# A change to a kernel

A Trainium2 kernel in raw Bass. Each change is traced through the code before it is run; then its result is given, and at the end why.

## The inputs

From the reference program:

~~~python
D_MODEL = 1024
BATCH = 1
SEQ = 512
DEPTH = 2
CHUNK = 64
N_META = 16
D_FF = 2816
N_BRANCH = 3
BRANCH_W = 512
RW_HEADS = 8
RW_HEAD = 64
RW_LORA_W = 64
RW_LORA_A = 64
RW_LORA_G = 128
RW_COLS = 3 * BRANCH_W + RW_LORA_W + RW_LORA_A + RW_LORA_G
RW_GN_EPS = 64e-5
ML_HEADS = 4
ML_HEAD = 128
ML_CONV = 4
ML_CHUNK = 64
ML_COLS = 4 * BRANCH_W + 2 * ML_HEADS
DSA_HEADS = 8
DSA_HEAD = 64
DSA_LATENT = 128
IDX_HEADS = 8
IDX_HEAD = 64
TOPK_MAX = 256
QBLOCK = 128
DSA_COLS = BRANCH_W + DSA_LATENT + IDX_HEADS * IDX_HEAD + IDX_HEAD + IDX_HEADS
GATE_COLS = N_BRANCH * D_MODEL
N_IN = RW_COLS + ML_COLS + DSA_COLS + GATE_COLS
NORM_EPS = 1e-6
kernel_name = "hybrid_rwkv7_mlstm_dsa_macaron_encoder"
_drawn_inputs = setup_inputs
def setup_inputs(seed: int = 0) -> dict:
    key = jax.random.key(seed)
    ks = iter(jax.random.split(key, 32))
    f32 = jnp.float32
    def nrm(shape, scale):
        return jax.random.normal(next(ks), shape, f32) * scale
    return {
        "x": nrm((BATCH, SEQ, D_MODEL), 1.0),
        "meta_tokens": nrm((N_META, D_MODEL), 1.0),
        "norm_gain": 1.0 + nrm((DEPTH, 6, D_MODEL), 0.02),
        "ffn_w_in": nrm((DEPTH, 2, D_MODEL, 2 * D_FF), D_MODEL ** -0.5),
        "ffn_w_out": nrm((DEPTH, 2, D_FF, D_MODEL), D_FF ** -0.5),
        "w_in": nrm((DEPTH, D_MODEL, N_IN), D_MODEL ** -0.5),
        "rw_mu": jax.random.uniform(next(ks), (DEPTH, RW_COLS), f32),
        "rw_w0": jnp.linspace(-6.5, -1.5, BRANCH_W, dtype=f32) + nrm((DEPTH, BRANCH_W), 0.1),
        "rw_w_up": nrm((DEPTH, RW_LORA_W, BRANCH_W), RW_LORA_W ** -0.5),
        "rw_a0": nrm((DEPTH, BRANCH_W), 0.1),
        "rw_a_up": nrm((DEPTH, RW_LORA_A, BRANCH_W), RW_LORA_A ** -0.5),
        "rw_g_up": nrm((DEPTH, RW_LORA_G, BRANCH_W), RW_LORA_G ** -0.5),
        "rw_k_k": 0.85 + nrm((DEPTH, BRANCH_W), 0.02),
        "rw_k_a": 1.0 + nrm((DEPTH, BRANCH_W), 0.02),
        "rw_r_k": nrm((DEPTH, RW_HEADS, RW_HEAD), 0.1),
        "rw_gn_gain": 1.0 + nrm((DEPTH, BRANCH_W), 0.02),
        "rw_gn_bias": nrm((DEPTH, BRANCH_W), 0.02),
        "ml_conv_w": nrm((DEPTH, ML_CONV, 2 * BRANCH_W), ML_CONV ** -0.5),
        "ml_conv_b": nrm((DEPTH, 2 * BRANCH_W), 0.02),
        "ml_i_bias": nrm((DEPTH, ML_HEADS), 0.1),
        "ml_f_bias": jnp.linspace(3.0, 6.0, ML_HEADS, dtype=f32) + nrm((DEPTH, ML_HEADS), 0.1),
        "ml_norm_gain": 1.0 + nrm((DEPTH, BRANCH_W), 0.02),
        "dsa_kv_norm": 1.0 + nrm((DEPTH, DSA_LATENT), 0.02),
        "dsa_w_uk": nrm((DEPTH, DSA_HEADS, DSA_HEAD, DSA_LATENT), DSA_HEAD ** -0.5),
        "dsa_w_uv": nrm((DEPTH, DSA_HEADS, DSA_LATENT, DSA_HEAD), DSA_LATENT ** -0.5),
        "w_branch": nrm((DEPTH, N_BRANCH, BRANCH_W, D_MODEL), BRANCH_W ** -0.5),
        "w_out": nrm((DEPTH, D_MODEL, D_MODEL), D_MODEL ** -0.5),
    }
def setup_inputs(seed=0):
    import zlib
    import numpy as np
    out = dict(_drawn_inputs(seed))
    spreads = {}
    factors = {'rw_k_k': 3.073,
     'rw_gn_gain': 2.938,
     'ml_conv_b': 2.812,
     'ml_i_bias': 64.0,
     'ml_norm_gain': 2.836,
     'dsa_kv_norm': 3.766}
    for name, (base, spread) in spreads.items():
        noise = np.random.default_rng([zlib.crc32(name.encode()), seed]).standard_normal(out[name].shape)
        drawn = base * np.exp(spread * noise) if base else spread * noise
        out[name] = __import__('jax').numpy.asarray(drawn.astype(out[name].dtype))
    for name, factor in factors.items():
        out[name] = (out[name] * factor).astype(out[name].dtype)
    return out
~~~

## The kernel

This version passes the check below. Parts that the changes do not touch are left out, as marked.

~~~python
import math
from contextlib import ExitStack
import numpy as np
import concourse.bass as bass
from concourse import mybir
F32 = mybir.dt.float32
F32R = mybir.dt.float32r
ALU = mybir.AluOpType
ACT = mybir.ActivationFunctionType
AX = mybir.AxisListType.X
ds = bass.ds
P = 128
D_MODEL, SEQ, N_META, DEPTH, D_FF = 1024, 512, 16, 2, 2816
T = SEQ + N_META
H2 = T // 2
KD = D_MODEL // P
# ... lines 17 to 23 left out
N_IN = C_GATE + 3 * D_MODEL
EPS = 1e-6
# ... lines 26 to 34 left out
    0, 48, 80, 88, 102, 106, 110, 114, 118, 122, 126, 130, 134)
G_END = 135
T_R, T_K, T_V, T_WA, T_G = 0, 4, 8, 12, 13
T_MQ, T_MK, T_MV, T_MO = 14, 18, 22, 26
# ... lines 39 to 44 stand in the diff
    def __init__(self, t0):
        self.t0 = t0
        self.a, self.n = (2, H2) if t0 == 0 else (1, T - t0)
    def span(self, a):
# ... lines 49 to 52 left out
class Chain:
    def __init__(self, eng, s):
        self.eng, self.s, self.n, self.base = eng, s, 0, 0
    def __call__(self, ins):
        self.n += 1
        ins.then_inc(self.s, 1)
# ... lines 59 to 66 left out
def build_program(nc, x, meta_tokens, norm_gain, ffn_w_in, ffn_w_out, w_in, rw_mu, rw_w0, rw_w_up,
# ... lines 68 to 71 left out
    with ctx:
# ... lines 73 to 77 left out
        def S(name):
            if name not in named:
                if len(named) == len(signals):
                    signals.append(sem(f"signal{len(signals)}"))
                named[name] = signals[len(named)]
            return named[name]
# ... lines 84 to 86 left out
        PS = ctx.enter_context(nc.psum_tensor("PS", [P, 8, 512], F32))
        h = sb(ctx, "h", [P, KD, T])
        fo = sb(ctx, "fo", [P, KD, T])
        uh = sb(ctx, "u_high", [P, KD, T], F32R)
        ul = sb(ctx, "u_low", [P, KD, T], F32R)
        ssq = nc.alloc_sbuf_tensor_at("ssq", [P, 3, T], F32, offset=nc.sbuf_base - 3 * T * 4)
        ident = sb(ctx, "ident", [P, P])
        ones = sb(ctx, "ones", [P, P])
# ... lines 95 to 101 left out
        dve_own, act_own, pool_own, pe_own = sem("dve_own"), sem("act_own"), sem("pool_own"), sem("pe_own")
# ... lines 103 to 109 left out
        def exact(dst, wh, wl, xh, xl, first, final):
            nc.tensor.matmul(dst, wh, xh, start=first, stop=False)
# ... lines 112 to 121 left out
        def token_sums(src, weights, nw):
            for m in range(4):
                for j, (t0, n) in enumerate(ST_):
                    c = 4 * nw * j + nw * m
                    last = nc.tensor.matmul(PS[0:n, 0, c:c + nw], src(m)[:, t0:t0 + n], weights, start=True, stop=True)
            return last
        def token_sums_out(rq, nw, a, b, op0, op1):
            c = 4 * nw * (len(ST_) - 1)
            n = ST_[-1][1]
            nc.vector.tensor_scalar(rq[:, 0:c], PS[:, 0, 0:c], a, b, op0, op1)
            return nc.vector.tensor_scalar(rq[0:n, c:c + 4 * nw], PS[0:n, 0, c:c + 4 * nw], a, b, op0, op1)
        def token_spread(lhs, m):
# ... lines 134 to 139 stand in the diff
            return ap.rearrange("p (a n) -> p a n", a=2)
        class Params:
            def __init__(self, st):
                self.pa = sb(st, "pa", [P, P])
                self.pb = sb(st, "pb", [P, P])
            def load(self, sp, l):
# ... lines 146 to 152 left out
                for src in (rw_mu, rw_w0, rw_a0, rw_k_k, rw_k_a, None, rw_gn_gain, rw_gn_bias,
                            ml_norm_gain, dsa_kv_norm):
                    if src is None:
# ... lines 156 to 159 left out
                    n = src.shape[-1] // P
                    sp.dma_start(pb[at:at + n, :], src[ds(l, 1)].rearrange("a (k p) -> (a k) p", p=P)
# ... lines 162 to 164 left out
            def turn(self, pe, bank):
                pe.wait_ge(S("params_come"), 13 * 16)
                nc.tensor.transpose(bank[:, 0:G_MU], self.pa[0:G_MU, :], ident[0:G_MU, 0:G_MU])
                n = G_END - G_MU
                nc.tensor.transpose(bank[:, G_MU:G_END], self.pb[0:n, :], ident[0:n, 0:n]
                                    ).then_inc(S("params_turned"), 1)
            def out(self, v, bank):
                v.wait_ge(S("params_turned"), 1)
                nc.vector.tensor_copy(prm[:], bank[:, 0:G_END]).then_inc(S("params"), 1)
        def phase_start(st):
            xt = sb(st, "xt", [P, 5, D_MODEL])
            firstp = Params(st)
            with nc.Block() as block:
# ... lines 178 to 183 left out
                @block.gpsimd
                def _(g):
                    own = Chain(g, pool_own)
                    own(g.memset(ident[:], 0.0))
                    own(g.affine_select(out=ident[:], in_=ident[:], compare_op=ALU.not_equal, fill=1.0,
                                        base=0, pattern=[[-1, P]], channel_multiplier=1))
                    g.sem_inc(S("ident"), 1)
                    g.memset(ones[:], 1.0)
                    own(g.memset(half_ones[:], 0.0))
                    for b in (0, 64):
                        own(g.memset(half_ones[b:b + 64, b:b + 64], 1.0))
                        own(g.tensor_copy(eye2[b:b + 64, :], ident[b:b + 64, b:b + 64]))
                    own(g.memset(pairmask[:], 1.0))
                    for b in (0, 64):
                        v = pairmask[b:b + 64]
# ... lines 199 to 205 left out
                    for kind, (value, step, base) in enumerate(
# ... lines 207 to 216 left out
                def _(pe):
                    pe.wait_ge(S("ident"), 1)
                    for j, (t0, n) in enumerate(QT):
                        pe.wait_ge(S(f"tokens_come{j}"), 16)
                        for q in range(2):
                            if j >= 4:
                                pe.wait_ge(S("h_out"), 2 * (j - 4) + q + 1)
                            for f in range(4):
                                c = (4 * q + f) * P
                                last = nc.tensor.transpose(PS[:, 2 * (j % 4) + q, f * P:f * P + n],
                                                           xt[0:n, j, c:c + P], ident[0:n, 0:n])
# ... lines 228 to 233 stand in the diff
                    nc.vector.memset(ssq[:], 0.0).then_inc(dve_own, 1)
                    for j, (t0, n) in enumerate(QT):
                        for q in range(2):
                            v.wait_ge(S("turned"), 2 * j + q + 1)
                            nc.vector.tensor_copy(h[:, 4 * q:4 * q + 4, t0:t0 + n], PS[:, 2 * (j % 4) + q].rearrange(
                                "p (f n) -> p f n", n=P)[:, :, 0:n]).then_inc(S("h_out"), 1)
                    firstp.out(v, PS[:, 2])
        class Lead:
            def __init__(self, st, ring, pre, banks, later):
# ... lines 243 to 249 stand in the diff
                return prm[:, self.pre + k:self.pre + k + 1]
            def root(self, act, x):
                act.wait_ge(S("recip"), x + 1)
                nc.scalar.activation(self.rq[:, x], self.rq[:, x], ACT.Sqrt).then_inc(S("rsqrt"), 1)
            def scalar(self, act, between=None):
                nc.scalar.activation(self.rq[:, 0], ones[:, 0:8], ACT.Sqrt).then_inc(S("table"), 1)
# ... lines 256 to 260 left out
                for k in range(KD):
                    act.wait_ge(S("h_new"), k + 1)
                    if self.later:
                        nc.scalar.activation(uh[:, k], h[:, k], ACT.Copy, scale=self.gain(k)).then_inc(S("u_high"), 1)
                    if k >= 2:
                        act.wait_ge(S("h_summed"), k - 1)
                    nc.scalar.activation(self.ring[k % 2], h[:, k], ACT.Square).then_inc(S("squares"), 1)
# ... lines 268 to 272 left out
                else:
                    self.root(act, 1)
                    for k in range(KD):
                        act.wait_ge(S("normed"), k + 1)
# ... lines 277 to 287 stand in the diff
                    last = nc.tensor.matmul(self.spread[:, t0:t0 + n],
                                            self.rq[0:n, x, j:j + 1].broadcast_to([n, P]), ident[0:n, 0:n],
                                            start=True, stop=True)
                last.then_inc(S("spread"), 1)
            def occupy(self, pe, count):
# ... lines 293 to 307 stand in the diff
                    last = nc.tensor.matmul(self.wide_sums[:, a], ones[:], self.ring[k % 2][:, a * H2:(a + 1) * H2],
                                            start=k == 0, stop=k == KD - 1)
                last.then_inc(S("h_summed"), 1)
            def factor(self, v, own, x):
# ... lines 312 to 319 stand in the diff
                own = Chain(v, S("norm_own"))
                v.wait_ge(S("table"), 1)
                own(nc.vector.memset(self.rq[:], 1.0))
                v.wait_ge(S("summed"), 1)
                self.factor(v, own, 0)
                v.wait_ge(S("spread"), 1)
                def low(k):
                    v.wait_ge(S("u_high"), k + 1)
                    nc.vector.scalar_tensor_tensor(out=ul[:, k], in0=h[:, k], scalar=self.gain(k),
                                                   in1=uh[:, k].bitcast(F32), op0=ALU.mult, op1=ALU.subtract
# ... lines 330 to 338 stand in the diff
                    low(KD - 1)
                v.wait_ge(S("h_summed"), KD)
                if self.later:
                    own(nc.vector.tensor_scalar(halves(rs[:]), self.wide_sums, 1.0 / D_MODEL, EPS, ALU.mult, ALU.add))
# ... lines 343 to 347 left out
                def subtract(k):
                    v.wait_ge(S("u_high"), k + 1)
                    nc.vector.tensor_tensor(ul[:, k], self.ring[k % 4], uh[:, k].bitcast(F32), ALU.subtract
                                            ).then_inc(S("u_low"), 1)
                for k in range(KD):
                    if k >= 4:
                        v.wait_ge(S("u_low"), k - 3)
                    nc.vector.scalar_tensor_tensor(out=self.ring[k % 4], in0=h[:, k], scalar=self.gain(k),
# ... lines 356 to 360 left out
        def phase_post_norm(st):
            lead = Lead(st, None, None, (4, 6, 0), False)
            with nc.Block() as block:
                @block.scalar
                def _(act):
                    lead.scalar(act)
                @block.tensor
                def _(pe):
                    lead.tensor_post(pe)
                @block.vector
                def _(v):
                    lead.vector(v)
        class Out:
# ... lines 374 to 379 left out
            def put(self, act, m, ready):
# ... lines 381 to 385 left out
                if m >= 2:
                    act.wait_ge(S("added"), max(1, m - 2))
                nc.scalar.activation(cut.of(ssq[:, m % 2]), ps, ACT.Square).then_inc(S("out_squares"), 1)
                nc.scalar.activation(cut.of(fo[:, m]), ps, ACT.Copy, scale=self.gs[:, m:m + 1]
                                     ).then_inc(S("out_put"), 1)
            def add(self, v):
                for m in range(1, KD - 1):
                    v.wait_ge(S("out_squares"), m + 1)
                    if m == 1 and self.cut.t0:
                        nc.vector.memset(ssq[:, 1:3, 0:self.cut.t0], 0.0)
                    if m > 1:
                        v.wait_ge(S("added"), m - 1)
                    t = slice(self.cut.t0, T)
                    nc.vector.tensor_tensor(ssq[:, 2, t], ssq[:, 2, t] if m > 1 else ssq[:, 0, t], ssq[:, m % 2, t],
                                            ALU.add).then_inc(S("added"), 1)
        def phase_ffn(hh, hl, l, which, pre, gain, cut):
            with ExitStack() as st:
# ... lines 403 to 412 left out
                first = [(t, k0) for k0 in (0, 4) for t in range(2)] + [(t, k0) for t in (2, 3) for k0 in (0, 4)]
                out = Out(st, gain, 0.5, S("unit_done"), cut)
                lead = Lead(st, [hid[:, 0], hid[:, 1]], pre, (4, 6, 0), True)
                nextp = Params(st) if which and l + 1 < DEPTH else None
                with nc.Block() as block:
                    @block.sync
                    def _(sp):
                        def load(n, r, src):
                            sp.wait_ge(S("split"), n + 1)
                            sp.sem_inc(S("asked"), 1)
                            sp.dma_start(W[:, r, 0:src.shape[1]], src).then_inc(landed[r], 16)
                        sp.sem_inc(S("split"), R)
                        for n, (t, k0) in enumerate(first):
                            load(n, n % R, wi[:, k0:k0 + 4, t // 2 * P + t % 2 * D_FF:t // 2 * P + t % 2 * D_FF + P])
                        if nextp:
                            nextp.load(sp, l + 1)
# ... lines 429 to 449 left out
                    def _(pe):
# ... lines 451 to 464 left out
                        lead.tensor_post(pe)
                        for k in range(KD):
# ... lines 467 to 472 left out
                            lead.tensor_square(pe, k)
# ... lines 474 to 480 left out
                        for u in range(NOUT):
                            m, (k0, nk) = u // len(PARTS), PARTS[u % len(PARTS)]
                            pe.wait_ge(S("split"), NIN + u + 1 + R)
                            if k0 == 0:
                                if m < 4:
                                    pe.wait_ge(dve_evac, 2 * KF + m + 1)
                                else:
                                    pe.wait_ge(S("out_put"), m - 3)
# ... lines 489 to 492 left out
                                    half = cut.span(a)
                                    last = exact(PS[:, 2 * (m % 4) + a, 0:cut.n], WH[:, u % R, k - k0], WL[:, u % R, k - k0],
                                                 hh[:, k, half], hl[:, k, half], k == 0, k == KF - 1)
                            last.then_inc(S("unit_done"), 1)
# ... lines 497 to 505 stand in the diff
                            act.wait_ge(landed[r], 16 * turn + 16)
                            act.wait_ge(S("unit_done"), n + 1)
                            act.sem_inc(S("act_passed"), 1)
                            nc.scalar.activation(WH[:, r, 0:nk], W[:, r, 0:nk], ACT.Copy).then_inc(S("high"), 1)
# ... lines 510 to 515 left out
                        lead.scalar(act, first_high)
# ... lines 517 to 535 left out
                    def _(v):
                        lead.vector(v)
# ... lines 538 to 563 left out
                        out.add(v)
                        if nextp:
                            v.wait_ge(S("gs"), 1)
                            nextp.out(v, PS[:, 0])
# ... lines 568 to 571 left out
        def phase_merge(gates, vg, y_of, mh, ml, ring, l, gain, cut, st):
            R = 4
            W, WH, WL = ring
# ... lines 575 to 590 left out
            at_unit = {u: i for i, u in enumerate(units)}
# ... lines 592 to 596 left out
            with nc.Block() as block:
                @block.sync
                def _(sp):
                    for u, (kind, s, m, k0) in enumerate(units):
# ... lines 601 to 604 left out
                        src = (wb[:, 4 * s:4 * s + 4, m * P:(m + 1) * P] if kind == "b" else
                               wo[:, k0:k0 + 4, m * P:(m + 1) * P] if kind == "o" else
                               wv[:, k0:k0 + 4, C_GATE + s * D_MODEL + m * P:C_GATE + s * D_MODEL + (m + 1) * P])
                        sp.dma_start(W[:, u % R], src).then_inc(landed[u % R], 16)
# ... lines 609 to 650 left out
                def _(pe):
                    for u, (kind, s, m, k0) in enumerate(units):
# ... lines 653 to 663 left out
                        else:
                            if k0 == 0:
# ... lines 666 to 669 left out
                                else:
                                    pe.wait_ge(S("out_put"), m - 3)
                            dst, x, high_, low_, nk = PS[:, 2 * (m % 4):2 * (m % 4) + cut.a, 0:cut.n], k0, mh, ml, KD
                        for j in range(4):
                            if kind == "b" and m == 0:
                                pe.wait_ge(S("y_low"), 4 * s + j + 1)
                            if kind == "o" and m == 0:
                                pe.wait_ge(S("mixture"), k0 + j + 1)
                            for a in range(cut.a):
                                half = cut.span(a)
# ... lines 680 to 687 stand in the diff
                    own = Chain(v, dve_own)
                    tt = nc.vector.tensor_tensor
                    def y_low(s):
                        for k in range(4):
# ... lines 692 to 699 left out
                    for s in (1, 2):
                        y_low(s)
                        for m in range(KD):
# ... lines 703 to 713 left out
                            own(tt(x, x, part[:, q % 2, cut.t0:T], ALU.add))
# ... lines 715 to 717 left out
                    out.add(v)
        def phase_end(st):
            ot = sb(st, "ot", [P, 4, D_MODEL])
# ... lines 721 to 745 left out
        def phase_rwkv(pj, pj_dsa, tok, y_of, l, st):
            s1, s2, s3, s4 = (sb(st, f"rw_s{i}", [P, 4, T]) for i in range(4))
            gup = sb(st, "gup", [P, BW])
            rq = sb(st, "rw_rq", [P, 8 * len(ST_)])
# ... lines 750 to 753 left out
            wide = sb(early, "wide", [P, 4, len(ST_), P])
            def widen(wide, name):
                for m in range(4):
                    nc.vector.tensor_copy(
                        wide[:, m].rearrange("p j (b n) -> p j b n", b=2),
                        rq[:].rearrange("p (j c) -> p j c", c=8)[:, :, 2 * m:2 * m + 2].unsqueeze(3)
                        .broadcast_to([P, len(ST_), 2, 64])).then_inc(S(name), 1)
# ... lines 761 to 773 left out
            raw = fo[:, 0:4]
            RAW = 4
            lead = Lead(early, [s4[:, i] for i in range(4)], G_NORM + 2 * KD, (0, 2, 1), False)
# ... lines 777 to 794 left out
            with nc.Block() as block:
                @block.sync
                def _(sp):
                    for u in range(dense.RING):
                        dense.load(sp, u)
                    for dst, src in ((lora[0:64], rw_w_up), (lora[64:P], rw_a_up), (gup[:], rw_g_up)):
                        sp.dma_start(dst, src[ds(l, 1)].rearrange("a k n -> (a k) n")).then_inc(loaded, 16)
# ... lines 802 to 814 left out
                def _(v):
                    own = Chain(v, dve_own)
                    nc.vector.tensor_scalar(omm[:], prm[:, G_MU:G_MU + 14], -1.0, 1.0, ALU.mult, ALU.add
                                            ).then_inc(S("omm"), 1)
                    own(nc.vector.tensor_scalar(omka[:], prm[:, G_KA:G_KA + 4], -1.0, 1.0, ALU.mult, ALU.add))
                    lead.vector(v)
                    own(nc.vector.memset(rq[:], 1.0))
                    def mix(i):
                        t = ORDER[i]
                        v.wait_ge(S("d_out"), i + 1)
                        own(nc.vector.scalar_tensor_tensor(
                            out=pj[:, t, 1:T], in0=raw[:, i % RAW, 0:T - 1], scalar=col(G_MU, t), in1=pj[:, t, 1:T],
                            op0=ALU.mult, op1=ALU.add))
# ... lines 828 to 837 left out
                    own(nc.vector.tensor_tensor_scan(fl(s2[:]), fl(s3[:]), fl(s1[:]), 0.0, ALU.mult, ALU.add))
# ... lines 839 to 842 left out
                    own(token_sums_out(rq, 2, 1e-24, 0.0, ALU.max, ALU.add))
                    nc.vector.reciprocal(rq[:], rq[:]).then_inc(S("kappa_recip"), 1)
# ... lines 845 to 853 left out
                    for m in range(4):
                        own(nc.vector.tensor_scalar(s4[:, m], a_[:, m], col(G_KA, m), omka[:, m:m + 1],
                                                    ALU.mult, ALU.add))
# ... lines 857 to 873 left out
                def _(act):
# ... lines 875 to 880 left out
                    def decay(dst, src, scale):
                        nc.scalar.activation(dst, src, ACT.Exp, scale=scale).then_inc(S("decays"), 1)
                    act.wait_ge(S("omm"), 1)
                    lead.scalar(act, lambda act, k: dense.after(act, 0 if k is None else 4, False)
# ... lines 885 to 922 left out
                    nc.scalar.activation(rq[:], rq[:], ACT.Sqrt).then_inc(S("kappa_rsqrt"), 1)
# ... lines 924 to 931 left out
                def _(pe):
# ... lines 933 to 940 left out
                    def spread_out(m):
# ... lines 942 to 944 left out
                        for j, (t0, n) in enumerate(ST_):
# ... lines 946 to 950 left out
                    lead.tensor_post(pe)
                    for k in range(KD):
                        lead.tensor_square(pe, k)
                    lead.spread_out(pe, 1)
                    lead.occupy(pe, 8)
# ... lines 956 to 976 left out
                    for j, (t0, n) in enumerate(QT):
# ... lines 978 to 1007 left out
            with nc.Block() as block:
                @block.vector
                def _(v):
                    own = Chain(v, dve_own)
                    tt = nc.vector.tensor_tensor
                    def add_inputs(p, c):
# ... lines 1014 to 1016 left out
                        tt(state[:], sps, nn[:, c], ALU.add).then_inc(S("state"), 1)
                    nc.vector.memset(state[:], 0.0).then_inc(S("state"), 1)
                    for g in range(NG):
# ... lines 1020 to 1027 left out
                        own(tt(za[:], sg[:, s, :, 0], eye2[:].unsqueeze(1).broadcast_to([P, GC, 64]), ALU.add))
# ... lines 1029 to 1035 left out
                        own(tt(zb[:], zps, za[:], ALU.add))
# ... lines 1037 to 1040 left out
                        tt(za[:], zps, zb[:], ALU.add).then_inc(S("powers"), 1)
                        v.wait_ge(S("last_factor"), g + 1)
                        tt(zb[:], zps, za[:], ALU.add).then_inc(S("inverse"), 1)
# ... lines 1044 to 1052 left out
                        for c in range(GC):
                            tt(qp[:, c].rearrange("p (a t) -> p a t", a=4), zps[:, c].rearrange("p (a t) -> p a t", a=4),
                               tokens(r_, g, c), ALU.add)
                        v.wait_ge(S("decayed"), GC * (g + 1))
                        own(tt(mm[:].rearrange("p c a n -> p c (a n)"), mm[:].rearrange("p c a n -> p c (a n)"),
                               PS[:, 0:GC, 0:256], ALU.add))
# ... lines 1059 to 1062 left out
                def _(act):
                    copy = lambda dst, src: nc.scalar.activation(dst, src, ACT.Copy)
# ... lines 1065 to 1098 left out
                def _(pe):
                    def both(dst, lhs, rhs, start=True, stop=True):
                        for sl in PAR:
                            last = nc.tensor.matmul(dst(sl), lhs(sl), rhs(sl), start=start, stop=stop,
                                                    skip_group_check=True)
# ... lines 1104 to 1119 left out
                    for g in range(NG):
# ... lines 1121 to 1134 left out
                        for c in range(GC):
                            whole = lambda t, sl: t[sl, GC * g + c].rearrange("p a t -> p (a t)")
                            for k, src in enumerate((p_c, v_c, bt_c, ct_c)):
                                last = both(lambda sl: tps[sl, c, k], lambda sl: whole(src, sl), lambda sl: eye2[sl])
# ... lines 1139 to 1196 left out
            with nc.Block() as block:
# ... lines 1198 to 1201 left out
                def _(v):
                    own = Chain(v, dve_own)
# ... lines 1204 to 1216 left out
                    def joined(m):
                        v.wait_ge(S("scaled"), m + 1)
                        v.wait_ge(S("bonus_out"), m + 1)
                        stt(out=y[:, m], in0=y[:, m], scalar=col(G_GG, m), in1=s1[:, m], op0=ALU.mult, op1=ALU.add
                            ).then_inc(S("joined"), 1)
                    def gated(m):
                        v.wait_ge(S("joined"), m + 1)
                        v.wait_ge(S("gates"), m + 1)
                        stt(out=halves(y[:, m]), in0=halves(y[:, m]), scalar=col(G_GB, m), in1=pair(G_PAIR[m]),
                            op0=ALU.add, op1=ALU.mult).then_inc(S("gated"), 1)
                    bonus_terms(0)
                    for m in range(4):
                        v.wait_ge(S("sum_y"), m + 1)
                        stt(out=halves(y[:, m]), in0=pair(m), scalar=-1.0 / 64, in1=halves(y[:, m]),
                            op0=ALU.mult, op1=ALU.add).then_inc(S("centred"), 1)
# ... lines 1232 to 1235 left out
                    own(token_sums_out(rq, 2, 1.0 / 64, GN_EPS, ALU.mult, ALU.add))
                    nc.vector.reciprocal(rq[:], rq[:]).then_inc(S("var_recip"), 1)
# ... lines 1238 to 1249 left out
                def _(act):
# ... lines 1251 to 1254 left out
                    nc.scalar.activation(rq[:], rq[:], ACT.Sqrt).then_inc(S("var_rsqrt"), 1)
                @block.tensor
                def _(pe):
                    def sums(src, weights, q, name):
                        for a in range(2):
                            last = nc.tensor.matmul(pair(q)[:, a], weights, src[:, a * H2:(a + 1) * H2],
                                                    start=True, stop=True)
                        last.then_inc(S(name), 1)
                    def squares(m):
                        pe.wait_ge(S("y_squares"), m + 1)
                        for j, (t0, n) in enumerate(ST_):
# ... lines 1266 to 1269 left out
                    def bonus(m):
                        pe.wait_ge(S("bonus_terms"), m + 1)
                        sums(s2[:, m], half_ones[:], B_PAIR[m], "bonus")
                    def spread_out(m):
                        for j, (t0, n) in enumerate(ST_):
                            for b in range(2):
                                c = 8 * j + 2 * m + b
                                last = nc.tensor.matmul(spread(S_PAIR[m])[64 * b:64 * b + 64, t0:t0 + n],
                                                        rq[0:n, c:c + 1].broadcast_to([n, 64]), ident[0:n, 0:n],
                                                        start=True, stop=True)
                        last.then_inc(S("var_spread"), 1)
                    def gates(m):
                        sums(pj[:, T_G], gup[:, m * P:(m + 1) * P], G_PAIR[m], "gates")
                    for m in range(4):
                        sums(y[:, m], half_ones[:], m, "sum_y")
# ... lines 1285 to 1304 left out
        class Dense:
            UK, RING = 4, 3
            def __init__(self, st, wv, columns, put, banks, pair=False, ring=None, ahead=(), cut=WHOLE):
                if ring:
                    self.W, self.WH, self.WL = ring
# ... lines 1310 to 1317 left out
                self.bank = [banks[t % len(banks)] for t in range(self.tiles)]
                self.freed = [max([x + 1 for x in range(t) if self.bank[x] == self.bank[t]], default=0)
# ... lines 1320 to 1361 left out
            def product(self, u, j):
                r, (t, k0) = u % self.RING, self.order[u]
                k = k0 + j
                bank = self.bank[t]
                m = sum(n for _, _, n in self.columns[t])
                for a in range(self.cut.a):
                    half = self.cut.span(a)
                    last = exact(PS[0:m, bank + a, 0:self.cut.n], self.WH[:, r, j, 0:m], self.WL[:, r, j, 0:m],
# ... lines 1370 to 1391 left out
            def after(self, act, given, whole=True, upto=None):
                while whole and KD * (self.emptied + 1) <= given:
                    t = self.emptied
                    act.wait_ge(S("d_unit"), self.per * (t + 1))
                    bank = self.bank[t]
                    self.put(act, t, PS[:, bank:bank + self.cut.a, 0:self.cut.n]).then_inc(S("d_out"), 1)
# ... lines 1398 to 1401 left out
        def phase_dsa(pj, tok, of_ml, y_of, l, st):
# ... lines 1403 to 1419 left out
            NQ = len(QT)
# ... lines 1421 to 1438 left out
            with nc.Block() as block:
# ... lines 1440 to 1449 left out
                def _(pe):
                    def index(j, hd):
                        t0, n = QT[j + 1]
# ... lines 1453 to 1461 left out
                    def logits(j, hd):
                        t0, n = QT[j]
# ... lines 1464 to 1472 left out
                    def turn(j, hd):
                        n = QT[j][1]
# ... lines 1475 to 1478 left out
                        for m in list(range(1, j + 1)) + [0]:
                            if m == 0 and j == NQ - 1:
                                pe.wait_ge(S("y"), e // 2)
                            k0, kn = QT[m]
# ... lines 1483 to 1485 left out
                    def values(j, a):
                        n = QT[j][1]
# ... lines 1488 to 1491 left out
                        for m in range(j + 1):
                            k0, kn = QT[m]
                            for b in range(2):
                                hd = 2 * a + b
                                last = nc.tensor.matmul(PS[64 * b:64 * b + 64, 5, 0:n], vh[0:kn, m, 64 * hd:64 * hd + 64],
                                                        pt[0:kn, b, m, 0:n], start=m == 0, stop=m == j,
                                                        skip_group_check=True)
                        last.then_inc(S("value_made"), 1)
                    pe.wait_ge(S("ckv_squares"), 1)
                    for a in range(2):
                        last = nc.tensor.matmul(PS[:, a, 0:H2], ones[:], sq[:, a * H2:(a + 1) * H2],
# ... lines 1503 to 1517 left out
                    for j, (t0, n) in enumerate(QT):
# ... lines 1519 to 1524 left out
                    for j, (t0, n) in enumerate(QT):
# ... lines 1526 to 1545 left out
                def _(act):
                    def relus(j, hd):
                        s, q = j * H + hd, hd % 2
                        n1, nk1 = QT[j + 1][1], sum(QT[j + 1])
# ... lines 1550 to 1554 left out
                    def exponentials(j, hd):
                        n, nk = QT[j][1], sum(QT[j])
# ... lines 1557 to 1561 left out
                    def probabilities(j, hd):
                        n, nk = QT[j][1], sum(QT[j])
# ... lines 1564 to 1568 left out
                    def turned_out(j, hd):
                        n = QT[j][1]
# ... lines 1571 to 1580 left out
                    def values_out(j, a):
                        t0, n = QT[j]
# ... lines 1583 to 1595 left out
                    for j, (t0, n) in enumerate(QT):
# ... lines 1597 to 1625 left out
                def _(v):
                    own = Chain(v, dve_own)
                    assert TOPK == 16 * H
                    def scores(j):
                        n, nk = QT[j][1], sum(QT[j])
                        for hd in range(H):
# ... lines 1632 to 1636 left out
                            else:
                                own(nc.vector.scalar_tensor_tensor(
                                    out=score[0:n, 0:nk], in0=relu[0:n, q, 0:nk], scalar=wi[0:n, j, hd:hd + 1],
                                    in1=score[0:n, 0:nk], op0=ALU.mult, op1=ALU.add))
                            v.sem_inc(S("scored"), 1)
                        own(nc.vector.memset(score[0:64, nk - 64:nk], FILL))
                    def select(j):
                        n, nk = QT[j][1], sum(QT[j])
# ... lines 1645 to 1647 left out
                    own(nc.vector.tensor_scalar(halves(rs[:]), PS[:, 0:2, 0:H2], 1.0 / P, EPS, ALU.mult, ALU.add))
# ... lines 1649 to 1653 left out
                    for j, (t0, n) in enumerate(QT):
                        own(nc.vector.tensor_scalar(wi[0:n, j], tok[0:n, j, 0:H], 512.0 ** -0.5, None, ALU.mult))
                    own(nc.vector.memset(bias[:, 0, 0:N_META], 0.0))
                    for j, (t0, n) in enumerate(QT):
# ... lines 1658 to 1660 left out
                    for j, (t0, n) in enumerate(QT):
# ... lines 1662 to 1665 left out
                        def maxima(hd):
# ... lines 1667 to 1671 left out
                            own(nc.vector.tensor_tensor_reduce(
                                out=lg[0:n, q, 0:nk], in0=flat(2 * (hd % 2))[0:n, 0:nk], in1=bias[0:n, j % 2, 0:nk],
                                scale=1.0, scalar=TAKEN, op0=ALU.add, op1=ALU.max, accum_out=stat[0:n, q, 0:1]))
# ... lines 1675 to 1696 left out
                        if more:
                            nk1 = sum(QT[j + 1])
# ... lines 1699 to 1702 left out
        def phase_mlstm(pj, vg, tok, gates, y_of, ring, l, cut, st):
            H = 4
            MQ, MK, MO = 0, 4, 8
            NS = len(ST_)
# ... lines 1707 to 1713 left out
            one4 = ones[0:4, 0:1].broadcast_to([4, T])
# ... lines 1715 to 1719 left out
            den, floor = (sb(st, n, [P, 4 * len(ST_)]) for n in ("den", "floor"))
            hq = cv[:, MQ:MQ + 4]
            rq = sb(st, "ml_rq", [P, 4 * len(ST_)])
# ... lines 1723 to 1726 left out
            dense = Dense(st, w_in[ds(l, 1)].rearrange("a (k p) n -> p (a k) n", p=P),
                          [((0, C_GATE + P * (EARLY + t), P),) for t in range(KD)], put, (6, 2, 6, 2, 6, 2, 6, 6), ring=ring, ahead=branch_blocks(l)[0:4], cut=cut)
# ... lines 1729 to 1735 left out
            sums = lambda hd: PS[:, out_bank(hd), 64:64 + 4 * NS]
# ... lines 1737 to 1741 left out
            rest = ST_[-1][1]
            def spans(j0):
                return ((0, P), (P, T)) if j0 == 0 else ((j0, T),)
            with nc.Block() as block:
                @block.sync
                def _(sp):
                    for c, src in enumerate((ml_i_bias, ml_f_bias)):
                        sp.dma_start(ibf[:, c:c + 1], src[ds(l, 1)].rearrange("a h -> h a")).then_inc(loaded, 16)
# ... lines 1750 to 1752 left out
                def _(pe):
                    def scores(e):
                        hd, i = steps[e]
                        s0, n = ST_[i]
# ... lines 1757 to 1764 left out
                    def values(e):
                        hd, i = steps[e]
                        s0, n = ST_[i]
# ... lines 1768 to 1772 left out
                        for j0, j1 in spans(s0):
                            last = nc.tensor.matmul(
                                shifted(out_bank(hd))[:, j0:j1], vt[0:n, i, hd * P:(hd + 1) * P], ss[0:n, e % 2, j0:j1],
                                start=i == 0, stop=i == NS - 1 or j1 == P, skip_group_check=True)
                        last.then_inc(S("summed"), 1)
                    def column_sums(dst, src, hd, name):
                        for j, (t0, n) in enumerate(ST_):
                            last = nc.tensor.matmul(dst[0:n, 4 * j + hd:4 * j + hd + 1], src[:, t0:t0 + n],
                                                    ones[:, 0:1], start=True, stop=True, skip_group_check=True)
                        last.then_inc(S(name), 1)
                    def weight_sums(hd):
                        pe.wait_ge(S("weights"), NS * (hd + 1))
                        column_sums(sums(hd), weights, hd, "weight_sums")
                    def square_sums(hd):
                        pe.wait_ge(S("h_squares"), hd + 1)
                        column_sums(hsums(hd), hq[:, hd], hd, "h_sums")
                    def occupy(bank, count):
                        for _ in range(count):
                            nc.tensor.matmul(PS[:, bank, 2 * P:3 * P], ones[:], ones[:], start=True, stop=True,
                                             skip_group_check=True)
# ... lines 1793 to 1871 left out
                def _(v):
# ... lines 1873 to 1970 left out
                    for e, (hd, i) in enumerate(steps):
# ... lines 1972 to 1976 left out
                        if e >= 2:
                            v.wait_ge(S("summed"), e - 1)
# ... lines 1979 to 2002 left out
                def _(act):
# ... lines 2004 to 2039 left out
                    def sums_out(hd):
                        act.wait_ge(S("summed"), NS * (hd + 1))
# ... lines 2042 to 2072 left out
        for l in range(DEPTH):
# ... lines 2074 to 2080 left out
            with ExitStack() as outer:
# ... lines 2082 to 2085 left out
                with ExitStack() as late:
# ... lines 2087 to 2101 left out
                    ring = tuple(sb(outer, n, [P, 4, 4, P], dt)
# ... lines 2103 to 2133 left out
~~~

## The check

Each version is built for the chip and then run in the instruction-level simulator with its race detector on. The run must end, and the outputs must be finite and agree with the reference within bounds. A version can fail by a data race, a semaphore race, a deadlock, NaN or inf, wrong values, a read of memory that it has not written, or a refusal by the build. The simulator fills memory that was never written with NaN and refuses most reads of bytes that still belong to an earlier tile.

## Change 1, to the kernel above

~~~diff
--- before.py
+++ after.py
@@ -39,6 +39,7 @@
 T_DQ, T_CKV, T_QI = 30, 34, 35
 NPROJ = 39
 EARLY = 4
+POST_BANK = 4
 QT = [(0, N_META)] + [(N_META + P * j, P) for j in range(SEQ // P)]
 ST_ = [(s, min(P, T - s)) for s in range(0, T, P)]
 class Cut:
@@ -134,6 +135,15 @@
             for j, (t0, n) in enumerate(ST_):
                 last = nc.tensor.matmul(spread(m)[:, t0:t0 + n], lhs(j)[0:n], ident[0:n, 0:n], start=True, stop=True)
             return last
+        def token_square_sums(bank, src, first, last):
+            for j, (t0, n) in enumerate(ST_):
+                ins = nc.tensor.matmul(PS[0:n, bank, 64 * j:64 * j + 1], src[:, t0:t0 + n], ones[:, 0:1],
+                                       start=first and j == 0, stop=last, skip_group_check=True)
+            return ins
+        def early_sums(pe):
+            pe.wait_ge(S("out_put"), KD - 1)
+            pe.wait_ge(S("added"), KD - 2)
+            token_square_sums(POST_BANK, ssq[:, 2], True, False)
         def spread(m):
             return PS[:, 2 * m:2 * m + 2].rearrange("p a n -> p (a n)")[:, 0:T]
         def halves(ap):
@@ -228,6 +238,9 @@
                             last.then_inc(S("turned"), 1)
                     pe.wait_ge(S("h_out"), 4)
                     firstp.turn(pe, PS[:, 2])
+                    pe.wait_ge(dve_own, 2)
+                    pe.wait_ge(S("h_out"), 2 * len(QT))
+                    token_square_sums(POST_BANK, ssq[:, 2], True, False)
                 @block.vector
                 def _(v):
                     nc.vector.memset(fo[:], 0.0).then_inc(dve_own, 1)
@@ -243,7 +256,7 @@
                 self.ring, self.pre, self.later = ring, pre, later
                 self.rq = sb(st, "rq", [P, 2, 8])
                 self.idle = PS[:, banks[2], 0:P]
-                self.sums = PS[:, banks[0]]
+                self.bank = banks[0]
                 self.wide_sums = PS[:, banks[0]:banks[0] + 2, 0:H2]
                 self.spread = PS[:, banks[1]:banks[1] + 2].rearrange("p a n -> p (a n)")[:, 0:T]
             def gain(self, k):
@@ -277,11 +290,6 @@
                         nc.scalar.activation(uh[:, k], self.ring[k % 4], ACT.Copy).then_inc(S("u_high"), 1)
                         if between:
                             between(act, k)
-            def column_sums(self, src, first, last):
-                for j, (t0, n) in enumerate(ST_):
-                    ins = nc.tensor.matmul(self.sums[0:n, 64 * j:64 * j + 64], src[:, t0:t0 + n], ones[:, 0:64],
-                                           start=first and j == 0, stop=last, skip_group_check=True)
-                return ins
             def spread_out(self, pe, x):
                 pe.wait_ge(S("rsqrt"), x + 1)
                 for j, (t0, n) in enumerate(ST_):
@@ -293,15 +301,14 @@
                 for _ in range(count):
                     nc.tensor.matmul(self.idle, ones[:], ones[:], start=True, stop=True)
             def tensor_post(self, pe):
-                self.column_sums(ssq[:, 2], True, False)
-                self.column_sums(ssq[:, 1], False, True).then_inc(S("summed"), 1)
+                token_square_sums(POST_BANK, ssq[:, 1], False, True).then_inc(S("summed"), 1)
                 self.occupy(pe, 4)
                 self.spread_out(pe, 0)
                 self.occupy(pe, 12 if self.later else 8 if self.pre is not None else 0)
             def tensor_square(self, pe, k):
                 pe.wait_ge(S("squares"), k + 1)
                 if not self.later:
-                    self.column_sums(self.ring[k % 2], k == 0, k == KD - 1).then_inc(S("h_summed"), 1)
+                    token_square_sums(self.bank, self.ring[k % 2], k == 0, k == KD - 1).then_inc(S("h_summed"), 1)
                     self.occupy(pe, 1 if k < KD - 1 else 4)
                     return
                 for a in range(2):
@@ -312,8 +319,9 @@
                 full = len(ST_) - 1
                 m = ST_[full][1]
                 rq = self.rq[:, x]
-                nc.vector.tensor_scalar(rq[:, 0:full], self.sums[:, 0:64 * full:64], 1.0 / D_MODEL, EPS, ALU.mult, ALU.add)
-                own(nc.vector.tensor_scalar(rq[0:m, full:full + 1], self.sums[0:m, 64 * full:64 * full + 1], 1.0 / D_MODEL,
+                sums = PS[:, self.bank if x else POST_BANK]
+                nc.vector.tensor_scalar(rq[:, 0:full], sums[:, 0:64 * full:64], 1.0 / D_MODEL, EPS, ALU.mult, ALU.add)
+                own(nc.vector.tensor_scalar(rq[0:m, full:full + 1], sums[0:m, 64 * full:64 * full + 1], 1.0 / D_MODEL,
                                             EPS, ALU.mult, ALU.add))
                 nc.vector.reciprocal(rq, rq).then_inc(S("recip"), 1)
             def vector(self, v):
@@ -330,9 +338,9 @@
                                                    ).then_inc(S("u_low"), 1)
                 for k in range(KD):
                     own(nc.vector.tensor_tensor(fo[:, k], fo[:, k], self.spread, ALU.mult))
-                    nc.vector.tensor_tensor(h[:, k], h[:, k], fo[:, k], ALU.add).then_inc(S("h_new"), 1)
                     if self.later and k:
                         low(k - 1)
+                    nc.vector.tensor_tensor(h[:, k], h[:, k], fo[:, k], ALU.add).then_inc(S("h_new"), 1)
                 if self.pre is None:
                     return
                 if self.later:
@@ -497,9 +505,8 @@
                         if nextp:
                             pe.wait_ge(S("out_put"), KD - 3)
                             nextp.turn(pe, PS[:, 0])
-                        else:
-                            pe.wait_ge(S("out_put"), KD - 3)
-                            lead.occupy(pe, 7)
+                        early_sums(pe)
+                        lead.occupy(pe, 5)
                     @block.scalar
                     def _(act):
                         def high(n, turn, r, nk):
@@ -680,8 +687,8 @@
                                 last = exact(dst[:, a], WH[:, u % R, j], WL[:, u % R, j], high_[:, x + j, half],
                                              low_[:, x + j, half], x + j == 0, x + j == nk - 1)
                         last.then_inc(done, 1)
-                    pe.wait_ge(S("out_put"), KD - 3)
-                    for _ in range(7):
+                    early_sums(pe)
+                    for _ in range(5):
                         nc.tensor.matmul(PS[:, 0, 0:P], ones[:], ones[:], start=True, stop=True)
                 @block.vector
                 def _(v):
~~~

### Trace

1. Hunks in order.
 - `POST_BANK = 4`: a constant naming PSUM bank 4.
 - `token_square_sums` and `early_sums`: PE matmuls reading `src` and `ones[:, 0:1]`, writing one column at `64 * j` of a bank. Waits on `out_put` and `added`.
 - `phase_start`, tensor queue: waits `dve_own` 2 and `h_out` 10, then a square sum of `ssq[:, 2]` into bank 4.
 - `Lead.__init__`: `self.sums` becomes `self.bank`. `column_sums` is removed.
 - `tensor_post`: only `ssq[:, 1]` is summed, into bank 4 with start False. `tensor_square` uses the new helper on `self.bank`.
 - `factor`: reads bank 4 for x = 0, `self.bank` for x = 1.
 - `vector`: the add into `h[:, k]` moves behind `low(k - 1)`.
 - `phase_ffn` tail: the `else` goes; `early_sums(pe)` and `lead.occupy(pe, 5)` run always.
 - `phase_merge` tail: `early_sums`, then 5 filler matmuls instead of 7.

2. Helper shapes. `ST_` for T = 528 is (0,128), (128,128), (256,128), (384,128), (512,16). Output columns are 0, 64, 128, 192, 256, one fp32 each, inside one 2 KiB bank. The stationary operand is `src[:, t0:t0+n]`, the moving one is `ones[:, 0:1]`, both F32 SBUF: legal. Per token the result is the sum over partitions, the same number that the old 64 equal columns held. `factor` reads stride 64 over columns 0..192, then 256 on 16 partitions, so every column it reads is written.

3. Does the accumulation across two blocks hold? The first call has start True only at j = 0 with n = 128, which covers all four quadrants. The Trainium skill's PSUM page says such a matmul clears the bits of the whole bank on the quadrants written, and a matmul without the flag overwrites where the bit is clear and adds where it is set. So j = 1..4 overwrite, and the later pass over `ssq[:, 1]` adds. No printed start=True write to bank 4 falls between `early_sums` and the next `tensor_post`: the ffn filler goes to bank 0, the merge filler to bank 0, and `turn` to bank 0 or 2. What lines 451 to 464 and 946 to 949 issue is left out; on the printed lines this closes.

4. `early_sums` waits, with KD = 8. `added` is incremented for m = 1..6, six times, and the wait is 6: reachable, and `ssq[:, 2]` then holds squares 0..6. Slot m = 7 goes to `ssq[:, 1]`, left for `tensor_post`. `out_put` 7 means m = 0..6 are put. Bank 4 was last written by m = 6 (`2 * (6 % 4)` = 4), so its readers are finished: the Copy by `out_put`, the Square through `out_squares` 7 before `added` 6. The m = 7 products use banks 6 and 7. For a cut with t0 > 0, the memset of `ssq[:, 1:3, 0:t0]` precedes the first `added` on the same VectorE queue, and that queue is strict FIFO by the skill's TensorE page. No loop of waits is visible.

5. The moved add in `vector`, `later` true. k = 0: multiply, then h[0], `h_new` = 1. k = 1: multiply, `low(0)` waits `u_high` 1; ScalarE raises it after `h_new` 1: met. k = 4: `low(3)` waits `u_high` 4, needing `h_new` 4, given at k = 3; ScalarE's `h_summed` waits before it concern earlier chunks whose squares are already issued. k = 7: `low(6)` needs `h_new` 7, given at k = 6. After the loop `low(7)` needs `h_new` 8, given. No cycle.

6. `phase_start`, first waits. The two DVE memsets, `fo` and `ssq`, each increment `dve_own`, so 2 covers `ssq`. `h_out` gets 2 per j over five entries, 10 in all. Bank 4 was used by j = 2, q = 0 and is emptied by then. The new matmul starts after `firstp.turn` on bank 2, a different bank.

7. The remaining operand is `ones[:, 0:1]`. Who orders its write before this read? GpSimd does `own(g.affine_select(...))`, then `g.sem_inc(S("ident"), 1)`, and only then `g.memset(ones[:], 1.0)`, with no increment of its own. PE waits on `ident` 1, `tokens_come`, `h_out`, `params_come` and `dve_own`. `ident` is raised before the memset. `h_out` and `dve_own` come from VectorE, whose printed queue waits only on `turned`, `params_turned` and the like, raised by PE. `tokens_come` and `params_come` count loads; the lines issuing the token loads and part of `Params.load` are left out, but nothing printed ties them to the memset. No printed increment after that memset reaches PE. So PE's read of `ones` and Pool's write are unordered within the block: a data race. In time the memset probably lands early, so the values may be right, but nothing orders the pair.

8. `phase_ffn` tail when `nextp` exists (`which` = 1, l = 0). `nextp.turn(pe, PS[:, 0])` writes bank 0 columns 0:135 and raises `params_turned`. Formerly the filler was in the `else`. Now `lead.occupy(pe, 5)` follows also here. Its target is `self.idle = PS[:, banks[2], 0:P]` with banks (4, 6, 0): bank 0, columns 0:128. VectorE's `nextp.out(v, PS[:, 0])` copies columns 0:135 after `out.add(v)` and waits on `gs` and `params_turned`. Does anything hold the filler until that copy is finished? `early_sums` waits `added` 6, raised by the last add before the copy, not by the copy; `out_put` 7 is ScalarE's. No wait on `params` stands between.

9. So after `added` 6 the PE writes bank 0 while VectorE reads it. Each filler element is 128 ones summed, 128.0, so if it lands first, `prm` columns 0..127 for layer 1 become 128.0: wrong gains. If it overlaps, the skill's PSUM page calls two engines on one bank and quadrant a collision. Either way the pair is unordered, on every schedule.

10. `phase_merge` tail. The filler writes bank 0, last used by m = 4, put by `out_put` 5, and the wait is 7. No `turn` happens here. It closes.

11. Weighing. The `ones` race in `phase_start` is met first; the bank 0 overwrite in the first layer's second ffn is also an unordered pair and would corrupt parameters besides. Both are data races, and the detector is expected to stop the run before wrong values are compared.

Verdict before the run: it fails with a data race (chance of passing: 3 in 100).

### Result

The version failed with a data race.

~~~text
RaceCondition: Single-core race (core 0)
READ(ones_1) without proper synchronization with prior op WRITE(ones_1) which is Pool instruction #8, but this READ is only synchronized with Pool instructions through #7.
Prior Instruction I-80 :  PL Memset out=[dt.float32@ones_1_set:[[128, 128], [1, 128]]] mode=Const constant=1065353216 
Current Instruction I-214 :  PE Matmult wait:S[signal8]>=10 out=[dt.float32@PS_set+2048:[[4096, 128], [1, 1]]] in=[dt.float32@ones_1_set:[[128, 128], [1, 1]], dt.float32@ssq_49_set+1056:[[1584, 128], [1, 128]]] start_tensor_calc=True stop_tensor_calc=False tile_size=(128, 128) tile_position=(0, 0) 
~~~

## Trying a fix

Step 7 found this fault: the write is Pool instruction #8, `g.memset(ones[:], 1.0)`, while PE is synchronized only through #7; the `>=10` wait is `h_out`. The new read needs the memset completed before `ident`. Steps 8 and 9's bank 0 filler also needs mending.

~~~diff
--- before.py
+++ after.py
@@ -198,6 +198,6 @@
                     own(g.affine_select(out=ident[:], in_=ident[:], compare_op=ALU.not_equal, fill=1.0,
                                         base=0, pattern=[[-1, P]], channel_multiplier=1))
+                    own(g.memset(ones[:], 1.0))
                     g.sem_inc(S("ident"), 1)
-                    g.memset(ones[:], 1.0)
                     own(g.memset(half_ones[:], 0.0))
                     for b in (0, 64):
@@ -507,5 +507,6 @@
                             nextp.turn(pe, PS[:, 0])
                         early_sums(pe)
-                        lead.occupy(pe, 5)
+                        if not nextp:
+                            lead.occupy(pe, 5)
                     @block.scalar
                     def _(act):
~~~

PE's existing `ident` wait now covers `ones` as well as `ident`, because `own` most likely waits for completion as it does for `affine_select`. The fillers no longer touch bank 0 when parameters are turned there. The risks are one more `pool_own` increment, which a left-out absolute wait could miscount, and a left-out write to bank 4 before `tensor_post`. The printed lines show neither, so a pass is likely. Chance of passing: 85 in 100.

The patched version passed the check.

The pass confirms that PE's `ident` wait now orders the `ones` write before the read; the patched version was not run on a chip. That `own` waits for completion rests on left-out lines of `Chain`, as the forecast said with "most likely". The patch cures the race. The memset need not come before `ident` in particular: a separate signal raised once the memset has completed, and awaited by PE before the new read, would order the pair too. With the patch the first transposes also wait for the `ones` memset, and the five fillers are gone where `nextp` exists. No run tested the filler hunk alone, so it is not proven.

## Why change 1 failed

A read needs a synchronized path from the completion of the write, and a signal raised before the write supplies none; the rule comes from the message. In the version before the change the memset was equally bare, but no printed line of that block reads `ones`; the readers stand in later blocks. On a chip the order is equally missing, since engines meet only through semaphores by the Trainium skill's overview; the long transpose chain likely hides it (not run).

The second fault has its own rule: where one engine reads a bank and another rewrites the same quadrants of it, the rewrite must be ordered after the completion of the read. The `else` used to keep filler out of bank 0 when `nextp` exists (not run alone).

The trace in hindsight. Step 7 decided it, and the message confirms the write, the read and the missing link. Its reading of the loads rested partly on left-out lines; the message settles that.

Recounted: six `added` increments against a wait of 6, ten `h_out`, bank 4 for m = 6, and 128 ones summed to 128.0 all hold. Step 3 rested on left-out lines; the pass of the patched version fits it. The remark that the memset "probably lands early" was a guess that no run tests. The failing run never reached the fault of steps 8 and 9, and the patched version no longer has it.

To carry over. When a read of a constant moves into the block that sets it, check that an increment attached to the write or to a later compute instruction of its engine, or raised after a wait for its completion or an explicit drain, reaches the reader; a signal raised before the write says nothing about that write, and a bare `sem_inc` merely issued after it does not show that it has completed. When filler work loses its `else`, check which engine still reads its bank.
